# A change to a kernel

A Trainium2 kernel in Tile. Each change is traced through the code before it is run; then its result is given, and at the end why.

## The inputs

From the reference program:

~~~python
D_MODEL = 1024
BATCH = 1
SEQ = 256
DEPTH = 4
N_MIXERS = 3
MOBA_HEADS = 8
MOBA_HEAD_DIM = D_MODEL // MOBA_HEADS
MOBA_BLOCK = 256
MOBA_TOPK = 3
MOBA_Q_BLOCK = 64
SCONV_WIDTH = 3
GDN_HEADS = 8
GDN_HEAD_DIM = D_MODEL // GDN_HEADS
GDN_CONV_WIDTH = 4
GDN_CHUNK = 64
FFN_DIM = 2816
FFN_CONV_WIDTH = 3
NORM_EPS = 1e-6
NEG_INF = -1e30
N_MOBA = (DEPTH + 2) // 3
N_SCONV = (DEPTH + 1) // 3
N_GDN = DEPTH // 3
kernel_name = 'hybrid_moba_shortconv_gdn_convffn'
_drawn_inputs = setup_inputs
def setup_inputs(seed: int = 0) -> dict:
    key = jax.random.key(seed)
    ks = jax.random.split(key, 24)
    f32 = jnp.float32
    d = D_MODEL
    def dense(k, shape):
        return jax.random.normal(k, shape, f32) * (shape[-2] ** -0.5)
    def gain(k, shape):
        return 1.0 + 0.02 * jax.random.normal(k, shape, f32)
    def conv(k, shape):
        return jax.random.normal(k, shape, f32) * (shape[-2] ** -0.5)
    dt = jnp.exp(jax.random.uniform(ks[14], (N_GDN, GDN_HEADS), f32, math.log(1e-3), math.log(1e-1)))
    return {
        'x': jax.random.normal(ks[0], (BATCH, SEQ, d), f32),
        'mix_norm': gain(ks[1], (DEPTH, d)),
        'ffn_norm': gain(ks[2], (DEPTH, d)),
        'final_norm': gain(ks[3], (d,)),
        'moba_w_qkv': dense(ks[4], (N_MOBA, d, 3 * d)),
        'moba_w_o': dense(ks[5], (N_MOBA, d, d)),
        'sconv_w_in': dense(ks[6], (N_SCONV, d, 3 * d)),
        'sconv_conv': conv(ks[7], (N_SCONV, SCONV_WIDTH, d)),
        'sconv_w_out': dense(ks[8], (N_SCONV, d, d)),
        'gdn_w_in': dense(ks[9], (N_GDN, d, 4 * d + 2 * GDN_HEADS)),
        'gdn_conv': conv(ks[10], (N_GDN, GDN_CONV_WIDTH, 3 * d)),
        'gdn_a_log': jnp.log(jax.random.uniform(ks[11], (N_GDN, GDN_HEADS), f32, 1.0, 16.0)),
        'gdn_dt_bias': dt + jnp.log(-jnp.expm1(-dt)),
        'gdn_norm': gain(ks[12], (N_GDN, GDN_HEAD_DIM)),
        'gdn_w_o': dense(ks[13], (N_GDN, d, d)),
        'ffn_w_up': dense(ks[15], (DEPTH, d, 2 * FFN_DIM)),
        'ffn_conv': conv(ks[16], (DEPTH, FFN_CONV_WIDTH, 2 * FFN_DIM)),
        'ffn_w_down': dense(ks[17], (DEPTH, FFN_DIM, d)),
    }
def setup_inputs(seed=0):
    import zlib
    import numpy as np
    out = dict(_drawn_inputs(seed))
    spreads = {}
    factors = {}
    for name, (base, spread) in spreads.items():
        noise = np.random.default_rng([zlib.crc32(name.encode()), seed]).standard_normal(out[name].shape)
        drawn = base * np.exp(spread * noise) if base else spread * noise
        out[name] = jnp.asarray(drawn.astype(out[name].dtype))
    for name, factor in factors.items():
        out[name] = (out[name] * factor).astype(out[name].dtype)
    return out
~~~

## The kernel

This version passes the check below. Parts that the changes do not touch are left out, as marked.

~~~python
from contextlib import ExitStack
import numpy as np
import concourse.bass as bass
import concourse.tile as tile
from concourse import mybir
from concourse._compat import with_exitstack
F32 = mybir.dt.float32
F32R = mybir.dt.float32r
AF = mybir.ActivationFunctionType
ALU = mybir.AluOpType
PSUM = bass.MemoryType.PSUM
P = 128
D = 1024
T = 256
DEPTH = 4
KB = D // P
H = 8
FFN = 2816
FB = FFN // P
EPS = 1e-6
CH = 8
CW = CH * P
N_MOBA, N_SCONV, N_GDN = 2, 1, 1
G_H = 4
BLK = 32
NB = 5
NM = 6
GDN_FILL = "k0 k1 k2 k3 z0 z1 z2 z3 v0 v1 q0 q1 v2 v3 q2 q3"
WARM = 5
OUT = [slice(0, 1), slice(1, 3), slice(3, 5), slice(5, 7), slice(7, 8)]
TILE = 0.327
LAG = 1.75
L_HEAD, L_SOFTMAX, L_TURN, L_MIX, L_READY = 3.5, 9.0, 1.0, 2.5, 0.5
L_GATES, L_DECAYS, L_KEYS, L_QK, L_V, L_BLOCKS, L_JOIN, L_XI, L_OUT = 6.0, 3.0, 3.5, 7.0, 7.0, 10.0, 9.0, 2.0, 1.5
PV_MIX = 0
PV_FFN = PV_MIX + DEPTH * KB
PV_FIN = PV_FFN + DEPTH * KB
PV_SC = PV_FIN + KB
PV_GC = PV_SC + 3 * KB
PV_FC = PV_GC + 4 * 3 * KB
PV_GN = PV_FC + DEPTH * 3 * 2 * FB
PV_N = PV_GN + 1
C_ID = 0
C_ONE = C_ID + P
C_BASE = C_ONE + P
C_TRI = C_BASE + 3 * P
C_NEG = C_TRI + P
C_ST = C_NEG + P
C_N = C_ST + 2 * H
def constants():
    i = np.arange(P)
    c = np.zeros((P, C_N), np.float32)
    c[:, C_ID:C_ID + P] = np.eye(P)
    c[:, C_ONE:C_ONE + P] = 1.0
    dist0 = i[:, None] - i[None, :]
    dist1 = P + i[:, None] - np.arange(2 * P)[None, :]
    base = np.concatenate([dist0, dist1], 1).astype(np.float32)
    c[:, C_BASE:C_BASE + 3 * P] = np.where(base >= 0, base, 1e33)
    c[:, C_TRI:C_TRI + P] = i[:, None] <= i[None, :]
    c[:, C_NEG:C_NEG + P] = np.where(i[None, :] >= i[:, None], 0.0, -1e30)
    c[:, C_ST:C_ST + 2 * H] = i[:, None] % (2 * H) == np.arange(2 * H)[None, :]
    return c
def plan(n_k, *cuts):
    return [(g, ks) for groups, cut in cuts for ks in (range(cut), range(cut, n_k)) for g in groups if ks]
PAIRS = [(n, n + 1) for n in range(0, KB, 2)]
PLAN_ALL = plan(KB, (PAIRS, KB))
PLAN_HALVES = plan(KB, (PAIRS, KB // 2))
PLAN_DOWN = plan(FB, (PAIRS[:2], FB - 5), (PAIRS[2:3], FB), ([(KB - 2,), (KB - 1,)], FB))
QK_GROUPS = [(0, 1)] + [(h,) for h in range(2, H)]
class Stream:
    RAW, AHEAD, FINE = 4, 5, 4
    def __init__(self, nc, pool, dram, n):
        self.nc, self.pool, self.dram, self.n = nc, pool, dram, n
        self.raw, self.parts = {}, {}
        self.loaded = self.split = self.piece = 0
        self.at = 0
        self.later = []
    def pieces(self, c):
        n = 2 if c < self.FINE else 1
        return [slice(i * CW // n, (i + 1) * CW // n) for i in range(n)]
    def load_piece(self):
        c = self.loaded
        if c < self.n:
            if self.piece == 0:
                self.raw[c] = self.pool.tile([P, CW], F32, name="wraw", bufs=self.RAW)
            s = self.pieces(c)[self.piece]
            self.nc.sync.dma_start(out=self.raw[c][:, s], in_=self.dram[c][:, s])
            self.piece += 1
            if self.piece == len(self.pieces(c)):
                self.loaded, self.piece = c + 1, 0
                if c >= 8 and self.later:
                    out, src = self.later.pop(0)
                    self.nc.sync.dma_start(out=out, in_=src)
    def load(self):
        c = self.loaded
        while self.loaded == c and c < self.n:
            self.load_piece()
    def convert(self):
        c = self.split
        if c < self.n:
# ... lines 101 to 103 left out
            hi = self.pool.tile([P, CW], F32R, name="whi", bufs=self.AHEAD + 1)
            lo = self.pool.tile([P, CW], F32R, name="wlo", bufs=self.AHEAD + 1)
# ... lines 106 to 111 left out
    def take(self, n=1):
        c, o = divmod(self.at, CH)
        if o == 0:
            self.parts.pop(c - 1, None)
            while self.split < min(self.n, c + self.AHEAD):
                self.convert()
        self.at += n
        hi, lo = self.parts[c]
        s = slice(o * P, (o + n) * P)
        return hi[:, s], lo[:, s]
class Weave:
    def __init__(self):
        self.t, self.done, self.steps = 0.0, {}, []
    def set(self, name, lag=0.0):
        self.done[name] = self.t + lag
    def add(self, step):
        self.steps.append([self.t, step])
    def due(self, at):
        return max((self.done.get(n, 1e9) for n in at), default=self.t) if isinstance(at, tuple) else at
    def pump(self):
        while True:
            step = next((s for s in self.steps if self.due(s[0]) <= self.t), None)
            if step is None:
                return
            try:
                cost, wait = next(step[1])
                self.t += cost
                step[0] = wait if isinstance(wait, tuple) else self.t + wait
            except StopIteration:
                self.steps.remove(step)
    def until(self, at):
        while self.due(at) > self.t:
            self.t = min([self.due(at)] + [self.due(s[0]) for s in self.steps])
            assert self.t < 1e9, (at, [s[0] for s in self.steps])
            self.pump()
    def run(self, fill):
        for f in fill:
            if isinstance(f, tuple):
                self.until(f)
            else:
                self.t += f
            self.pump()
        while self.steps:
            self.until(min(self.due(s[0]) for s in self.steps))
            self.pump()
@with_exitstack
def trunk(ctx: ExitStack, tc: tile.TileContext, xT, wstream, pvec, cst, wba, hv, out):
    nc = tc.nc
    V, S, G = nc.vector, nc.scalar, nc.gpsimd
    keep = ctx.enter_context(tc.tile_pool(name="keep", bufs=1))
    wpool = ctx.enter_context(tc.tile_pool(name="wpool", bufs=1))
    psum = ctx.enter_context(tc.tile_pool(name="psum", bufs=1, space=PSUM))
    tmp = ctx.enter_context(tc.tile_pool(name="tmp", bufs=2))
    x = keep.tile([P, KB, T], F32, name="x")
    xht = keep.tile([P, KB, T], F32R, name="xh")
    xlt = keep.tile([P, KB, T], F32R, name="xl")
    xh, xl = [[z[:, k, :] for k in range(KB)] for z in (xht, xlt)]
    pv = keep.tile([P, PV_N], F32, name="pv")
    cs = keep.tile([P, C_N], F32, name="cs")
    xg = []
    half8 = keep.tile([P, 2, 2 * H], F32, name="half8")
    V.memset(half8[:, 0], -0.5)
    V.memset(half8[:, 1], 0.5)
    warm = keep.tile([P, 2 * H], F32, name="warm")
    S.activation(warm, half8[:, 0], AF.Square)
    ws = Stream(nc, wpool, wstream, wstream.shape[0])
    nc.sync.dma_start(out=pv[:, :PV_SC], in_=pvec[:, :PV_SC])
    for k in range(KB):
        nc.sync.dma_start(out=x[:, k], in_=xT[:, k])
        ws.load_piece()
    nc.sync.dma_start(out=cs[:, :C_TRI], in_=cst[:, :C_TRI])
    ws.later = [(pv[:, PV_SC:], pvec[:, PV_SC:]), (cs[:, C_TRI:], cst[:, C_TRI:])]
    class Tensor:
        last = None
        def matmul(self, *a, **k):
            self.last = nc.tensor.matmul(*a, **k)
        def transpose(self, *a, **k):
            self.last = nc.tensor.transpose(*a, **k)
    PE = Tensor()
    idle = keep.tile([P, T], F32, name="idle")
    V.memset(idle, 0.0)
    for _ in range(WARM):
        PE.matmul(psum.tile([P, 512], F32, name="sm", bufs=4)[:, :T], lhsT=idle[:, :P], rhs=idle,
                  start=True, stop=True)
    def after(inst):
        tc.add_manual_dep(inst.ins, PE.last.ins.name, mybir.DependencyInfo(
            mybir.DependencyClass.NoSync, mybir.DependencyReason.SCHED_ONLY), reason="a DMA's latency")
# ... lines 199 to 201 left out
    def bank(tag, bufs=4):
        return psum.tile([P, 512], F32, name=tag, bufs=bufs)
    def col(c):
        return pv[:, c:c + 1]
    sums = []
    def feed(n, gain, square=True):
        xn = x[:, n, :]
        if gain is not None:
            S.activation(xh[n], xn, AF.Copy, scale=col(gain + n))
            V.scalar_tensor_tensor(xl[n], xn, col(gain + n), xh[n].bitcast(F32),
                                   op0=ALU.mult, op1=ALU.subtract)
        if square:
            squares(n, KB - 1 if gain is None else KB)
        if gain is None:
            S.activation(xg[0][:, n, :], xn, AF.Copy, scale=col(PV_FIN + n))
    def squares(n, apart=KB):
        if n == 0:
            sums.clear()
        sq = tmp.tile([P, T], F32, name="sq", bufs=5)
        S.activation(sq, x[:, n, :], AF.Square)
        if 0 < n < apart:
            G.tensor_add(sums[0], sums[0], sq)
        else:
            sums.append(sq)
    wv = Weave()
    ctx.enter_context(tc.manual_schedule(engines={mybir.EngineType.PE}))
    class Norm:
        def steps(self, copy=True):
# ... lines 230 to 238 left out
            ms = tmp.tile([P, 2], F32, name="ms")
            V.tensor_scalar(ms, ps[:, 0:2], 1.0 / D, EPS, op0=ALU.mult, op1=ALU.add)
            self.rt = tmp.tile([P, 2], F32, name="rt")
# ... lines 242 to 248 left out
            if copy:
                self.rb = tmp.tile([P, T], F32, name="rb")
# ... lines 251 to 254 left out
    def product(ps, n, rh, rl):
        for k in range(n):
            wh, wl = ws.take()
            PE.matmul(ps, lhsT=wh, rhs=rh[k], start=(k == 0), stop=False, skip_group_check=True)
            PE.matmul(ps, lhsT=wh, rhs=rl[k], start=False, stop=False, skip_group_check=True)
            PE.matmul(ps, lhsT=wl, rhs=rh[k], start=False, stop=(k == n - 1), skip_group_check=True)
            yield TILE
    def products(pss, ks, n, rh, rl, width=2):
        for k in ks:
            for ps in pss:
                for g in range(width):
                    wh, wl = ws.take()
                    po = ps[:, g * T:(g + 1) * T]
                    first, last = k == 0 and g == 0, k == n - 1
                    PE.matmul(po, lhsT=wh, rhs=rh[k], start=first, stop=False, skip_group_check=True)
                    PE.matmul(po, lhsT=wh, rhs=rl[k], start=False, stop=False, skip_group_check=True)
                    PE.matmul(po, lhsT=wl, rhs=rh[k], start=False, stop=last, skip_group_check=True)
                yield width * TILE
    def pairs(z):
        return z.rearrange("p (g t) -> p g t", g=2)
    def residual(n_k, rh, rl, gain, order, needs=None):
        pss = {}
        for blocks, ks in order:
# ... lines 278 to 288 left out
    def split(dst_h, dst_l, src):
        S.copy(dst_h, src)
        V.tensor_sub(dst_l, src, dst_h.bitcast(F32))
    def conv(y, u, taps):
        S.activation(y, u, AF.Copy, scale=col(taps[0]))
        for d, c in enumerate(taps[1:], 1):
            V.scalar_tensor_tensor(y[:, d:], u[:, :T - d], col(c), y[:, d:], op0=ALU.mult, op1=ALU.add)
    def ffn(l, gain):
        base = PV_FC + l * 3 * 2 * FB
        nm = Norm()
        with tc.tile_pool(name=f"ffn{l}", bufs=1) as pool:
            ah = pool.tile([P, FB, T], F32R, name="ah")
            al = pool.tile([P, FB, T], F32R, name="al")
            def gate(j, ps):
                yield 0, ("norm",)
                u = pool.tile([P, 2, T], F32, name="u", bufs=2)
                V.tensor_mul(u, pairs(ps), nm.rb2)
                y = pool.tile([P, 2, T], F32, name="y", bufs=2)
                for g in range(2):
                    conv(y[:, g, :], u[:, g, :],
                         [base + k * 2 * FB + g * FB + j for k in (2, 1, 0)])
                S.activation(y[:, 0, :], y[:, 0, :], AF.Silu)
                a = pool.tile([P, T], F32, name="a", bufs=2)
                V.tensor_mul(a, y[:, 0, :], y[:, 1, :])
                split(ah[:, j, :], al[:, j, :], a)
            def fill():
                for j in range(FB):
                    ps = bank("mm")
                    yield from products([ps], range(KB), KB, xh, xl)
                    if j == 0:
                        wv.add(nm.steps())
                    wv.add(gate(j, ps))
                yield from residual(FB, [ah[:, j, :] for j in range(FB)], [al[:, j, :] for j in range(FB)],
                                    gain, PLAN_DOWN)
            wv.run(fill())
    def moba(gain):
        scale = P ** -0.5
        nm = Norm()
        with tc.tile_pool(name="moba", bufs=1) as pool:
            rq = pool.tile([P, 2, T], F32, name="rq")
            pT = pool.tile([P, H, 3, P], F32, name="pT")
            v = pool.tile([P, 2, D], F32, name="v")
            oh = pool.tile([P, H, T], F32R, name="oh")
            ol = pool.tile([P, H, T], F32R, name="ol")
            rows = (slice(0, P), slice(P, 3 * P))
            def head(h, ps):
# ... lines 335 to 338 left out
                qk = pool.tile([P, 2, T], F32, name="qk", bufs=2)
                V.tensor_mul(qk, pairs(ps), rq)
                nb = pool.tile([P, 3 * P], F32, name="nb", bufs=2)
# ... lines 342 to 346 left out
                p = pool.tile([P, 3 * P], F32, name="p", bufs=2)
                st = pool.tile([P, 6], F32, name="st", bufs=2)
# ... lines 349 to 401 left out
    def sconv(gain):
        nm = Norm()
        with tc.tile_pool(name="sconv", bufs=1) as pool:
            r2 = pool.tile([P, T], F32, name="r2")
            yh = pool.tile([P, KB, T], F32R, name="yh")
            yl = pool.tile([P, KB, T], F32R, name="yl")
            def gate(j, pcx, pb):
                yield 0, ("norm",)
                if j == 0:
                    V.tensor_mul(r2, nm.rb, nm.rb)
                c = pool.tile([P, T], F32, name="c", bufs=2)
                V.tensor_mul(c, pcx[:, :T], r2)
                V.tensor_mul(c, c, pcx[:, T:])
                y = pool.tile([P, T], F32, name="y", bufs=2)
                conv(y, c, [PV_SC + k * KB + j for k in (2, 1, 0)])
                V.tensor_mul(y, y, nm.rb)
                V.tensor_mul(y, y, pb[:, :T])
                split(yh[:, j, :], yl[:, j, :], y)
            def fill():
                for j in range(KB):
                    pcx, pb = bank("mm"), bank("mm")
                    yield from products([pcx], range(KB), KB, xh, xl)
                    if j == 0:
                        wv.add(nm.steps())
                    yield from product(pb[:, :T], KB, xh, xl)
                    wv.add(gate(j, pcx, pb))
                yield from residual(KB, [yh[:, j, :] for j in range(KB)], [yl[:, j, :] for j in range(KB)], gain,
                                    PLAN_ALL)
            wv.run(fill())
    def gdn(gain):
        nm = Norm()
        NS = 2 * H
        NQ = P // BLK
        with tc.tile_pool(name="gdn", bufs=1) as pool, \
                tc.tile_pool(name="gdn_dram", bufs=1, space=bass.MemoryType.DRAM) as dram:
            wb = pool.tile([P, KB, 2 * H], F32, name="wb")
            hp = pool.tile([P, 2 * H], F32, name="hp")
            nc.sync.dma_start(out=wb, in_=wba)
            nc.sync.dma_start(out=hp, in_=hv)
            ws2 = pool.tile([P, KB, 4 * H], F32R, name="ws2")
            S.copy(ws2[:, :, :2 * H], wb)
            V.tensor_sub(ws2[:, :, 2 * H:], wb, ws2[:, :, :2 * H].bitcast(F32))
            bt = pool.tile([P, 2, H], F32, name="bt")
            g = pool.tile([P, 2, H], F32, name="g")
            gc = pool.tile([P, 3, H], F32, name="gc")
            dl = pool.tile([P, H], F32, name="dl")
            eg = pool.tile([P, H], F32, name="eg")
            neg = pool.tile([P, H], F32, name="neg")
            ln = pool.tile([P, 2, NS], F32, name="ln")
            le = pool.tile([P, 2, NS], F32, name="le")
            rn = pool.tile([P, 2, NS], F32, name="rn")
            sk = pool.tile([P, NS], F32, name="sk")
            sw = pool.tile([P, H], F32, name="sw")
            qq, kk = [pool.tile([P, H, T], F32, name=n) for n in ("qq", "kk")]
            kt = pool.tile([P, H, P], F32, name="kt")
            def big(dt=F32):
                return pool.tile([P, NS, P], dt, name="big", bufs=NB)
            def block():
                return pool.tile([P, 1024], F32, name="block", bufs=1)
            dt, aq = big(), big()
            o = {}
            def taps(q, h):
                return [PV_GC + k * 3 * KB + q * KB + h for k in (3, 2, 1, 0)]
            def gates():
                e = pool.tile([P, 2, H], F32, name="e")
                ea = pool.tile([P, H], F32, name="ea")
# ... lines 468 to 472 left out
                gs = pool.tile([4 * H, T], F32, name="gs")
                S.copy(gs, pg[:4 * H, :T])
                yield 0, LAG
                pba = bank("sm")
                for t in range(2):
                    PE.matmul(pba[:, t * 16:(t + 1) * 16], lhsT=gs[:, t * P:(t + 1) * P],
                              rhs=cs[:4 * H, C_ST:C_ST + 2 * H], start=True, stop=True)
                with tc.high_priority():
                    for t in range(2):
                        V.tensor_scalar(bt[:, t, :], pba[:, t * 16:t * 16 + H], nm.rt[:, t:t + 1], None,
                                        op0=ALU.mult)
                        V.scalar_tensor_tensor(g[:, t, :], pba[:, t * 16 + H:t * 16 + 16], nm.rt[:, t:t + 1],
                                               hp[:, H:], op0=ALU.mult, op1=ALU.add)
                    S.activation(bt, bt, AF.Exp, scale=-1.0)
                    S.activation(e, g, AF.Abs)
                    S.activation(e, e, AF.Exp, scale=-1.0)
                    S.activation(ea, hp[:, :H], AF.Exp)
                    S.activation(e, e, AF.Ln, bias=1.0)
                    V.scalar_tensor_tensor(g, g, 0.0, e, op0=ALU.max, op1=ALU.add)
                    V.scalar_tensor_tensor(g, g, -1.0, ea.unsqueeze(1).to_broadcast([P, 2, H]),
                                           op0=ALU.mult, op1=ALU.mult)
                    V.tensor_scalar(bt, bt, 1.0, None, op0=ALU.add)
                    V.reciprocal(bt, bt)
                yield 0.1, L_GATES
                pg = bank("sm")
                PE.matmul(pg[:, 0:2 * H], lhsT=tri, rhs=g.rearrange("p a b -> p (a b)"), start=True, stop=False,
# ... lines 499 to 501 left out
                with tc.high_priority():
                    V.tensor_copy(gc.rearrange("p a b -> p (a b)"), pg[:, :3 * H])
                yield 0.1, LAG
                for m0 in range(0, NS, 4):
                    pd = bank("sm")
                    for i in range(4):
                        h, t = divmod(m0 + i, 2)
                        PE.matmul(pd[:, i * P:(i + 1) * P], lhsT=g[:, t, h:h + 1].to_broadcast([P, P]),
                                  rhs=tri, start=True, stop=True)
                    with tc.high_priority():
                        for i in range(4):
                            h, t = divmod(m0 + i, 2)
                            V.scalar_tensor_tensor(dt[:, m0 + i, :], pd[:, i * P:(i + 1) * P],
                                                   gc[:, t, h:h + 1], cs[:, C_NEG:C_NEG + P],
                                                   op0=ALU.subtract, op1=ALU.add)
                    yield 0.9, 0
                with tc.high_priority():
# ... lines 519 to 522 left out
                    S.activation(eg, gc[:, 1, :], AF.Exp)
                    V.tensor_scalar(neg, eg, -1.0, None, op0=ALU.mult)
                wv.set("decays", L_DECAYS)
            def mixed(q, n, ps, y):
                u = pool.tile([P, 2, T], F32, name="u", bufs=4)
                V.tensor_mul(u, pairs(ps), nm.rb2)
                for i in range(2):
                    conv(y[:, i, :], u[:, i, :], taps(q, n + i))
            def keys(n, ps):
# ... lines 532 to 534 left out
                S.activation(y, y, AF.Silu)
                yield 0, L_QK
                yield 0, ("decays",)
                pk = bank("sm")
                for i in range(4):
                    h, ts = n + i // 2, slice(i % 2 * P, (i % 2 + 1) * P)
                    PE.matmul(pk[:, i * P:(i + 1) * P], lhsT=kk[:, h, ts], rhs=kk[:, h, ts], start=True, stop=True)
                ms = slice(2 * n, 2 * n + 4)
                with tc.high_priority():
                    for i in range(4):
                        m = 2 * n + i
                        jk = pool.tile([P, P], F32, name="jk", bufs=1)
                        V.tensor_tensor_reduce(out=jk, in0=pk[:, i * P:(i + 1) * P], in1=ident, scale=1.0, scalar=0.0,
                                               op0=ALU.mult, op1=ALU.add, accum_out=ln[:, 1, m:m + 1])
                    V.tensor_scalar(le[:, 1, ms], ln[:, 1, ms], EPS, None, op0=ALU.add)
                    V.reciprocal(sk[:, ms], le[:, 1, ms])
                    s2 = sk[:, ms].rearrange("p (a t) -> p t a", t=2)
                    V.tensor_mul(s2, s2, bt[:, :, n:n + 2])
                    V.tensor_mul(sw[:, n:n + 2], s2[:, 0, :], dl[:, n:n + 2])
                    for i in range(4):
                        m = 2 * n + i
                        V.scalar_tensor_tensor(aq[:, m, :], pk[:, i * P:(i + 1) * P], sk[:, m:m + 1],
                                               dt[:, m, :], op0=ALU.mult, op1=ALU.mult)
                    for b in range(NQ):
                        bs = slice(b * BLK, (b + 1) * BLK)
                        with nc.allow_non_contiguous_dma(reason="32 values of a block's row"):
                            nc.sync.dma_start(out=o["d1"][b, ms].rearrange("m j c -> j m c"), in_=aq[bs, ms, bs])
                wv.set(f"k{n}", LAG)
                yield 0.9, L_KEYS
                pt = bank("sm")
                for i in range(2):
                    PE.transpose(pt[:, i * P:(i + 1) * P], kk[:, n + i, :P], ident)
                for i in range(2):
                    S.activation(kt[:, n + i, :], pt[:, i * P:(i + 1) * P], AF.Copy, scale=sw[:, n + i:n + i + 1])
                yield 0.22, 0
            def queries(n, ps):
                yield 0, ("norm",)
                y = qq[:, n:n + 2, :]
                mixed(0, n, ps, y)
                S.activation(y, y, AF.Silu)
                yield 0, L_QK
                if n == 0:
                    o["aq"] = big()
                pk, pt = bank("sm"), bank("sm")
                for i in range(4):
                    h, ts = n + i // 2, slice(i % 2 * P, (i % 2 + 1) * P)
                    PE.matmul(pk[:, i * P:(i + 1) * P], lhsT=kk[:, h, ts], rhs=qq[:, h, ts], start=True, stop=True)
                for i in range(4):
                    h, ts = n + i // 2, slice(i % 2 * P, (i % 2 + 1) * P)
                    PE.transpose(pt[:, i * P:(i + 1) * P], qq[:, h, ts], ident)
                for i in range(4):
                    m = 2 * n + i
                    V.scalar_tensor_tensor(o["aq"][:, m, :], pk[:, i * P:(i + 1) * P], sk[:, m:m + 1],
                                           dt[:, m, :], op0=ALU.mult, op1=ALU.mult)
                    jk = pool.tile([P, P], F32, name="jq", bufs=1)
                    S.activation(jk, pt[:, i * P:(i + 1) * P], AF.Square, accum_out=ln[:, 0, m:m + 1])
                if n == H - 2:
                    V.tensor_scalar(le[:, 0, :], ln[:, 0, :], EPS, float(P), op0=ALU.add, op1=ALU.mult)
                    G.tensor_tensor(rn[:, 0, :], le[:, 0, :], half8[:, 0, :], op=ALU.pow)
                wv.set(f"q{n}", LAG)
                yield 1.35, 0
            def values(n, ps):
                yield 0, ("norm",)
                y = pool.tile([P, 2, T], F32, name="u", bufs=4)
                mixed(2, n, ps, y)
                S.activation(y, y, AF.Silu)
                yield 0, L_V
                yield 0, ("lengths",)
                if n == 0:
                    o["r"] = big().rearrange("p (t a) i -> p t a i", t=2)
                pt = bank("sm")
                for i in range(4):
                    q, t = divmod(i, 2)
                    PE.transpose(pt[:, i * P:(i + 1) * P], y[:, q, t * P:(t + 1) * P], ident)
                for i in range(4):
                    q, t = divmod(i, 2)
                    m = 2 * (n + q) + t
                    S.activation(o["r"][:, t, n + q, :], pt[:, i * P:(i + 1) * P], AF.Copy, scale=rn[:, 1, m:m + 1])
                wv.set(f"v{n}", LAG)
                yield 0.44, 0
            zs, yhs, yls = {}, {}, {}
            def gate(n, ps):
                yield 0, ("norm",)
                z = zs[n] = pool.tile([P, 2, T], F32, name="z", bufs=4)
                V.tensor_mul(z, pairs(ps), nm.rb2)
                S.activation(z, z, AF.Silu)
                wv.set(f"z{n}")
            def invert():
                bl = block().rearrange("p (j c) -> p j c", j=BLK)
                xb = pool.tile([P, BLK // 2, BLK], F32, name="xb")
                xm = pool.tile([P, P + 8], F32, name="xm")
                xt = o["xt"] = big()
                G.memset(xb, 0.0)
                for s in range(2):
                    G.memset(xb[s * 64:(s + 1) * 64].rearrange("p j i -> p (j i)")[:, s::BLK + 2], 1.0)
                G.memset(xt, 0.0)
                yield 0, tuple(f"k{n}" for n in range(0, H, 2))
                G.tensor_tensor(rn[:, 1, :], le[:, 1, :], half8[:, 1, :], op=ALU.pow)
                wv.set("lengths", 2 * LAG)
                for s in range(2):
                    (G if s else nc.sync).dma_start(out=bl[s * 64:(s + 1) * 64], in_=o["d1"].rearrange("b m j c -> (b m) j c"))
                yield 0, L_BLOCKS
                busy = 0.0
                for k in range(BLK - 1):
                    n, r = k // 2 + 1, BLK - 1 - k
                    m = xm[:, :n * r].rearrange("p (n r) -> p n r", n=n)
                    first = V.tensor_mul(m, xb[:, :n, k:k + 1].to_broadcast([P, n, r]),
                                         bl[:, k:k + 1, k + 1:].to_broadcast([P, n, r]))
                    if busy == 0:
                        after(first)
                    V.tensor_sub(xb[:, :n, k + 1:], xb[:, :n, k + 1:], m)
                    busy += 2 * (0.16 + n * r / 960)
                    if busy > 1.2 or k == BLK - 2:
                        yield 0, 1.8 * busy
                        busy = 0.0
                d2 = dram.tile([2, NQ, NS, BLK // 2, BLK], F32, name="d2")
                nc.sync.dma_start(out=d2.rearrange("s b m i c -> (s b m) i c"), in_=xb)
                x2 = pool.tile([P, NS, BLK], F32, name="x2")
                with nc.allow_non_contiguous_dma(reason="32 values of a block's row"):
                    for b in (0, 2, 1, 3):
                        for s in range(2):
                            (G if s else nc.sync).dma_start(
                                out=xt[b * BLK + s:(b + 1) * BLK:2, :, b * BLK:(b + 1) * BLK],
                                in_=d2[s, b].rearrange("m i c -> i m c"))
                yield 0, L_JOIN
                xi = block()[:64].rearrange("p (m i) -> p m i", m=NS)
                with tc.high_priority():
                    after(G.memset(xi, 0.0))
                    for b in (0, 2, 1):
                        bs = slice(b * BLK, (b + 1) * BLK)
                        V.transpose(x2[bs] if b == 2 else xi[bs, :, bs], xt[bs, :, bs])
                yield 0, L_XI
                yield from join_half(BLK, (0, 64), (0,), lambda r, m: xi[r, m, r] if r.start == 0 else x2[r, m, :],
                                     lambda r, m: xt[r, m, r], xi, xt)
                yield from join_half(64, (0,), (), lambda r, m: xi[:, m, :], lambda r, m: xt[r, m, r], xi, xt)
                wv.set("inverse", LAG)
            def join_half(n, starts, lower, xi_of, xt_of, xi, xt):
                w = 512 // n
                groups = [range(m, min(m + w, NS)) for m in range(0, NS, w)]
                cols = lambda z, m: z[m // w][:, m % w * n:(m % w + 1) * n]
                wide = lambda z, r: z[r, :].rearrange("p (m i) -> p m i", i=n)
                pp = [bank("sm") for _ in groups]
                pm = [pool.tile([P, w, n], F32, name="m4", bufs=NM) for _ in groups]
                for b in starts:
                    up, dn = slice(b, b + n), slice(b + n, b + 2 * n)
                    for gi, gr in enumerate(groups):
                        for m in gr:
                            PE.matmul(cols(pp, m)[dn], lhsT=aq[up, m, dn], rhs=xi_of(up, m), start=True, stop=True)
                        with tc.high_priority():
                            if b + gi == 0:
                                S.mul(pm[gi][dn], wide(pp[gi], dn), -1.0)
                            else:
                                V.tensor_scalar(pm[gi][dn], wide(pp[gi], dn), -1.0, None, op0=ALU.mult)
                yield 1.4 * len(starts) * n / 32, LAG
                pzt = [bank("sm") for _ in groups]
                for b in starts:
                    up, dn = slice(b, b + n), slice(b + n, b + 2 * n)
                    for gi, gr in enumerate(groups):
                        ms = slice(gr[0], gr[-1] + 1)
                        for m in gr:
                            PE.matmul(cols(pzt, m)[up], lhsT=pm[gi][dn, m % w, :], rhs=xt_of(dn, m), start=True, stop=True)
                        with tc.high_priority():
                            (S.copy if b + gi else V.tensor_copy)(xt[up, ms, dn], wide(pzt[gi], up))
                    if b in lower:
                        pz = [bank("sm") for _ in groups]
                        for gi, gr in enumerate(groups):
                            ms = slice(gr[0], gr[-1] + 1)
                            for m in gr:
                                PE.matmul(cols(pz, m)[dn], lhsT=xt_of(dn, m), rhs=pm[gi][dn, m % w, :], start=True, stop=True)
                            with tc.high_priority():
                                S.copy(xi[dn, ms, up], wide(pz[gi], dn))
                yield 1.4 * (len(starts) + len(lower)) * n / 32, LAG
            def m4():
                return pool.tile([P, G_H, P], F32, name="m4", bufs=NM)
            def heads(s, one):
                ps = bank("sm")
                for a in range(G_H):
                    one(ps[:, a * P:(a + 1) * P], G_H * s + a)
                return ps
            def solve(s, t):
                pw = heads(s, lambda p, h: PE.matmul(p, lhsT=o["xt"][:, 2 * h + t, :], rhs=o["r"][:, t, h, :],
                                                     start=True, stop=True))
                w = m4()
                S.copy(w.rearrange("p a i -> p (a i)"), pw)
                return w
            def scores(s, t, w):
                return heads(s, lambda p, h: PE.matmul(p, lhsT=o["aq"][:, 2 * h + t, :], rhs=w[:, h % G_H, :],
                                                       start=True, stop=True))
            def finish(s, t, ot):
                if "og" not in o:
                    o["og"] = big().rearrange("p (a t) i -> p a t i", t=2)
                f = pool.tile([P, 2, G_H], F32, name="f", bufs=4)
                rq = rn[:, 0, 2 * G_H * s + t:2 * G_H * (s + 1):2]
                for a in range(G_H):
                    jk = pool.tile([P, P], F32, name="jq", bufs=1)
                    S.activation(jk, ot[:, a, :], AF.Square, scale=rq[:, a:a + 1], accum_out=f[:, 0, a:a + 1])
                V.tensor_scalar(f[:, 0, :], f[:, 0, :], 1.0 / P, EPS, op0=ALU.mult, op1=ALU.add)
                G.tensor_tensor(f[:, 1, :], f[:, 0, :], half8[:, 0, :G_H], op=ALU.pow)
                V.tensor_mul(f[:, 1, :], f[:, 1, :], rq)
                on = m4()
                V.tensor_mul(on, ot, f[:, 1, :].unsqueeze(2).to_broadcast([P, G_H, P]))
                yield 0, 3 * LAG
                pt = heads(s, lambda p, h: PE.transpose(p, on[:, h % G_H, :], ident))
                S.copy(o["og"][:, G_H * s:G_H * (s + 1), t, :], pt.rearrange("p (a i) -> p a i", a=G_H))
                wv.set(f"f{s}{t}")
                yield 0.44, 0
            def chunks(s):
                hs = slice(G_H * s, G_H * (s + 1))
                four = lambda p: p.rearrange("p (a i) -> p a i", a=G_H)
                yield 0, ("inverse", f"v{G_H * s}", f"v{G_H * s + 2}")
                w = solve(s, 0)
                yield 0.87, LAG
                pst = heads(s, lambda p, h: PE.matmul(p, lhsT=kt[:, h, :], rhs=w[:, h % G_H, :], start=True, stop=True))
                st = m4()
                S.copy(st.rearrange("p a i -> p (a i)"), pst)
                yield 0.87, (f"q{G_H * s}", f"q{G_H * s + 2}")
                wv.add(finish(s, 0, four(scores(s, 0, w))))
                yield 0.87, LAG / 2
                ps = heads(s, lambda p, h: PE.matmul(p, lhsT=kk[:, h, P:], rhs=st[:, h % G_H, :], start=True, stop=True))
                for a in range(G_H):
                    h = G_H * s + a
                    V.scalar_tensor_tensor(o["r"][:, 1, h, :], ps[:, a * P:(a + 1) * P], neg[:, h:h + 1],
                                           o["r"][:, 1, h, :], op0=ALU.mult, op1=ALU.add)
                pq = heads(s, lambda p, h: PE.matmul(p, lhsT=qq[:, h, P:], rhs=st[:, h % G_H, :], start=True, stop=True))
                qs = m4()
                V.tensor_mul(qs, four(pq), eg[:, hs].unsqueeze(2).to_broadcast([P, G_H, P]))
                yield 1.74, LAG
                w = solve(s, 1)
                yield 0.87, LAG
                po = scores(s, 1, w)
                V.tensor_add(qs, qs, four(po))
                yield 0.87, LAG
                yield from finish(s, 1, qs)
                for n in range(G_H * s, G_H * (s + 1), 2):
# ... lines 769 to 771 left out
                    yh, yl = [y[:, q, n % G_H:n % G_H + 2, :] for q in range(2)]
                    for i in range(2):
                        yhs[n + i], yls[n + i] = yh[:, i, :], yl[:, i, :]
                    z = zs.pop(n)
                    V.scalar_tensor_tensor(z, o["og"][:, n:n + 2].rearrange("p a t i -> p a (t i)"), col(PV_GN), z,
                                           op0=ALU.mult, op1=ALU.mult)
                    split(yh, yl, z)
                wv.set(f"o{s}", L_OUT)
            def fill():
                for n in list(wv.done):
                    if n != "norm":
                        wv.done.pop(n)
                o["d1"] = dram.tile([NQ, NS, BLK, BLK], F32, name="d1")
                for job in GDN_FILL.split():
                    ps = bank("mm")
                    yield from products([ps], range(KB), KB, xh, xl)
                    n = 2 * int(job[1:])
                    if job == "k0":
                        wv.add(nm.steps())
                        wv.add(gates())
                        wv.add(invert())
                        for s in range(2):
                            wv.add(chunks(s))
                    wv.add({"k": keys, "q": queries, "v": values, "z": gate}[job[0]](n, ps))
                yield from residual(KB, yhs, yls, gain, PLAN_HALVES, {0: ("o0",), KB // 2: ("o1",)})
            wv.run(fill())
# ... lines 798 to 800 left out
    for l in range(DEPTH):
        kind = l % 3
        subs.append((lambda g, l=l, kind=kind: moba(g) if kind == 0 else sconv(g) if kind == 1
                     else gdn(g), PV_FFN + l * KB))
        subs.append((lambda g, l=l: ffn(l, g), PV_MIX + (l + 1) * KB if l + 1 < DEPTH else None))
    for f, g in subs:
        if g is None:
            fin = ctx.enter_context(tc.tile_pool(name="fin", bufs=1))
            xg.append(fin.tile([P, KB, T], F32, name="xg"))
        f(g)
    nm = Norm()
    wv.add(nm.steps(copy=False))
    wv.run([])
    for i, n in enumerate(OUT):
        o = xg[0][:, n, :]
        V.tensor_mul(o, o, nm.rb.unsqueeze(1).to_broadcast([P, n.stop - n.start, T]))
        (nc.scalar if i % 2 else nc.sync).dma_start(out=out[:, n], in_=o)
def tiles(w, cols):
    k = w.shape[0] // P
    t = w.reshape(k, P, w.shape[1] // P, P).transpose(2, 0, 1, 3)
    return t[np.asarray(cols)].reshape(-1, P, P)
def turns(t, n, g):
    return t.reshape(-1, g, n, P, P).transpose(0, 2, 1, 3, 4)
def planned(w, order):
    t = tiles(w, range(KB)).reshape(KB, -1, P, P)
    return np.concatenate([t[list(g), ks.start:ks.stop].swapaxes(0, 1).reshape(-1, P, P) for g, ks in order])
def pack(t):
    return t.reshape(-1, CH, P, P).transpose(0, 2, 1, 3).reshape(-1, P, CW)
def layout(a):
    a = {k: np.asarray(v) for k, v in a.items()}
    parts = []
    n_of = [0, 0, 0]
    for l in range(DEPTH):
# ... lines 834 to 836 left out
        if kind == 0:
            w = a["moba_w_qkv"][j]
            qk = [turns(tiles(w, [c for h in hs for c in (h, H + h)]), KB, 2 * len(hs)) for hs in QK_GROUPS]
            parts.append(pack(np.concatenate([t.reshape(-1, P, P) for t in qk])))
            v = w[:, 2 * D:].reshape(KB, P, 2, 4, P).transpose(2, 0, 3, 1, 4).reshape(-1, P, P)
            parts.append(pack(v))
            parts.append(pack(planned(a["moba_w_o"][j], PLAN_HALVES)))
        elif kind == 1:
            w = a["sconv_w_in"][j]
            cx = turns(tiles(w, [c for i in range(KB) for c in (KB + i, 2 * KB + i)]), KB, 2)
            b = tiles(w, range(KB)).reshape(KB, KB, P, P)
            parts.append(pack(np.concatenate([cx.reshape(KB, 2 * KB, P, P), b], 1)))
            parts.append(pack(planned(a["sconv_w_out"][j], PLAN_ALL)))
        else:
            w = a["gdn_w_in"][j][:, :4 * D]
            cols = []
            for job in GDN_FILL.split():
                n = "qkvz".index(job[0]) * H + 2 * int(job[1:])
                cols += [n, n + 1]
# ... lines 856 to 859 left out
    cols = lambda z: z.reshape(-1, P).T
    pvec = np.concatenate([cols(a[k]) for k in ("mix_norm", "ffn_norm", "final_norm", "sconv_conv",
                                                "gdn_conv", "ffn_conv", "gdn_norm")], 1)
    return {
        "xT": np.ascontiguousarray(a["x"][0].T.reshape(KB, P, T).transpose(1, 0, 2)),
        "wstream": np.concatenate(parts, 0),
        "pvec": np.ascontiguousarray(pvec),
        "cst": constants(),
        "wba": np.ascontiguousarray(a["gdn_w_in"][0][:, 4 * D:].reshape(KB, P, 2 * H).transpose(1, 0, 2)),
        "hv": np.ascontiguousarray(np.broadcast_to(
            np.concatenate([a["gdn_a_log"][0], a["gdn_dt_bias"][0]])[None], (P, 2 * H))),
    }
def kernel(**inputs):
# ... lines 873 to 876 left out
    args = [nc.dram_tensor(n, v.shape, mybir.dt.from_np(v.dtype), kind="ExternalInput").ap()
            for n, v in arrays.items()]
    args.append(nc.dram_tensor("out", (P, KB, T), F32, kind="ExternalOutput").ap())
# ... lines 880 to 882 left out
    got = r.results[0]["out"]
    return np.ascontiguousarray(got.transpose(1, 0, 2).reshape(D, T).T)[None]
~~~

## The check

Each version is built for the chip and then run in the instruction-level simulator with its race detector on. The run must end, and the outputs must be finite and agree with the reference within bounds. A version can fail by a data race, a semaphore race, a deadlock, NaN or inf, wrong values, a read of memory that it has not written, or a refusal by the build. The simulator fills memory that was never written with NaN and refuses most reads of bytes that still belong to an earlier tile. Tile gives a tile its slot at its first write; tiles of one tag take their slots in the order in which the code first writes them, while other ready work may be reordered; a deadlock over slots is found when the kernel is built.

## Change 1, to the kernel above

~~~diff
--- before.py
+++ after.py
@@ -25,13 +25,13 @@
 BLK = 32
 NB = 5
 NM = 6
-GDN_FILL = "k0 k1 k2 k3 z0 z1 z2 z3 v0 v1 q0 q1 v2 v3 q2 q3"
+GDN_FILL = "k0 k1 k2 k3 z0 v0 z1 z2 v1 z3 q0 q1 v2 v3 q2 q3"
 WARM = 5
 OUT = [slice(0, 1), slice(1, 3), slice(3, 5), slice(5, 7), slice(7, 8)]
 TILE = 0.327
 LAG = 1.75
 L_HEAD, L_SOFTMAX, L_TURN, L_MIX, L_READY = 3.5, 9.0, 1.0, 2.5, 0.5
-L_GATES, L_DECAYS, L_KEYS, L_QK, L_V, L_BLOCKS, L_JOIN, L_XI, L_OUT = 6.0, 3.0, 3.5, 7.0, 7.0, 10.0, 9.0, 2.0, 1.5
+L_GATES, L_DECAYS, L_KEYS, L_QK, L_V, L_BLOCKS, L_JOIN, L_XI, L_OUT = 6.0, 3.0, 3.5, 6.5, 7.0, 7.0, 9.0, 2.0, 1.5
 PV_MIX = 0
 PV_FFN = PV_MIX + DEPTH * KB
 PV_FIN = PV_FFN + DEPTH * KB
@@ -46,7 +46,8 @@
 C_TRI = C_BASE + 3 * P
 C_NEG = C_TRI + P
 C_ST = C_NEG + P
-C_N = C_ST + 2 * H
+C_EO = C_ST + 2 * H
+C_N = C_EO + 2
 def constants():
     i = np.arange(P)
     c = np.zeros((P, C_N), np.float32)
@@ -59,6 +60,7 @@
     c[:, C_TRI:C_TRI + P] = i[:, None] <= i[None, :]
     c[:, C_NEG:C_NEG + P] = np.where(i[None, :] >= i[:, None], 0.0, -1e30)
     c[:, C_ST:C_ST + 2 * H] = i[:, None] % (2 * H) == np.arange(2 * H)[None, :]
+    c[:, C_EO:C_EO + 2] = i[:, None] % 2 == np.arange(2)[None, :]
     return c
 def plan(n_k, *cuts):
     return [(g, ks) for groups, cut in cuts for ks in (range(cut), range(cut, n_k)) for g in groups if ks]
@@ -558,7 +560,9 @@
                     for b in range(NQ):
                         bs = slice(b * BLK, (b + 1) * BLK)
                         with nc.allow_non_contiguous_dma(reason="32 values of a block's row"):
-                            nc.sync.dma_start(out=o["d1"][b, ms].rearrange("m j c -> j m c"), in_=aq[bs, ms, bs])
+                            nc.sync.dma_start(out=o["d1"][ms, b].rearrange("m j c -> j m c"), in_=aq[bs, ms, bs])
+                    G.dma_start(out=o["bl"][2 * NQ * ms.start:2 * NQ * ms.stop], in_=o["d1"][ms].rearrange(
+                        "m b j c -> (m b) (j c)").unsqueeze(1).to_broadcast([4 * NQ, 2, BLK * BLK]))
                 wv.set(f"k{n}", LAG)
                 yield 0.9, L_KEYS
                 pt = bank("sm")
@@ -588,9 +592,9 @@
                                            dt[:, m, :], op0=ALU.mult, op1=ALU.mult)
                     jk = pool.tile([P, P], F32, name="jq", bufs=1)
                     S.activation(jk, pt[:, i * P:(i + 1) * P], AF.Square, accum_out=ln[:, 0, m:m + 1])
-                if n == H - 2:
-                    V.tensor_scalar(le[:, 0, :], ln[:, 0, :], EPS, float(P), op0=ALU.add, op1=ALU.mult)
-                    G.tensor_tensor(rn[:, 0, :], le[:, 0, :], half8[:, 0, :], op=ALU.pow)
+                ms = slice(2 * n, 2 * n + 4)
+                V.tensor_scalar(le[:, 0, ms], ln[:, 0, ms], EPS, float(P), op0=ALU.add, op1=ALU.mult)
+                G.tensor_tensor(rn[:, 0, ms], le[:, 0, ms], half8[:, 0, :4], op=ALU.pow)
                 wv.set(f"q{n}", LAG)
                 yield 1.35, 0
             def values(n, ps):
@@ -620,19 +624,18 @@
                 S.activation(z, z, AF.Silu)
                 wv.set(f"z{n}")
             def invert():
-                bl = block().rearrange("p (j c) -> p j c", j=BLK)
+                bl = o["bl"].rearrange("p (j c) -> p j c", j=BLK)
                 xb = pool.tile([P, BLK // 2, BLK], F32, name="xb")
                 xm = pool.tile([P, P + 8], F32, name="xm")
                 xt = o["xt"] = big()
                 G.memset(xb, 0.0)
                 for s in range(2):
-                    G.memset(xb[s * 64:(s + 1) * 64].rearrange("p j i -> p (j i)")[:, s::BLK + 2], 1.0)
+                    G.tensor_copy(xb.rearrange("p j i -> p (j i)")[:, s::BLK + 2],
+                                  cs[:, C_EO + s:C_EO + s + 1].to_broadcast([P, BLK // 2]))
                 G.memset(xt, 0.0)
                 yield 0, tuple(f"k{n}" for n in range(0, H, 2))
                 G.tensor_tensor(rn[:, 1, :], le[:, 1, :], half8[:, 1, :], op=ALU.pow)
                 wv.set("lengths", 2 * LAG)
-                for s in range(2):
-                    (G if s else nc.sync).dma_start(out=bl[s * 64:(s + 1) * 64], in_=o["d1"].rearrange("b m j c -> (b m) j c"))
                 yield 0, L_BLOCKS
                 busy = 0.0
                 for k in range(BLK - 1):
@@ -645,17 +648,17 @@
                     V.tensor_sub(xb[:, :n, k + 1:], xb[:, :n, k + 1:], m)
                     busy += 2 * (0.16 + n * r / 960)
                     if busy > 1.2 or k == BLK - 2:
-                        yield 0, 1.8 * busy
+                        yield 0, 1.25 * busy
                         busy = 0.0
-                d2 = dram.tile([2, NQ, NS, BLK // 2, BLK], F32, name="d2")
-                nc.sync.dma_start(out=d2.rearrange("s b m i c -> (s b m) i c"), in_=xb)
+                d2 = dram.tile([NS, NQ, 2, BLK // 2, BLK], F32, name="d2")
+                nc.sync.dma_start(out=d2.rearrange("m b s i c -> (m b s) i c"), in_=xb)
                 x2 = pool.tile([P, NS, BLK], F32, name="x2")
                 with nc.allow_non_contiguous_dma(reason="32 values of a block's row"):
                     for b in (0, 2, 1, 3):
                         for s in range(2):
                             (G if s else nc.sync).dma_start(
                                 out=xt[b * BLK + s:(b + 1) * BLK:2, :, b * BLK:(b + 1) * BLK],
-                                in_=d2[s, b].rearrange("m i c -> i m c"))
+                                in_=d2[:, b, s].rearrange("m i c -> i m c"))
                 yield 0, L_JOIN
                 xi = block()[:64].rearrange("p (m i) -> p m i", m=NS)
                 with tc.high_priority():
@@ -685,7 +688,7 @@
                                 S.mul(pm[gi][dn], wide(pp[gi], dn), -1.0)
                             else:
                                 V.tensor_scalar(pm[gi][dn], wide(pp[gi], dn), -1.0, None, op0=ALU.mult)
-                yield 1.4 * len(starts) * n / 32, LAG
+                yield 1.05 * len(starts) * n / 32, LAG
                 pzt = [bank("sm") for _ in groups]
                 for b in starts:
                     up, dn = slice(b, b + n), slice(b + n, b + 2 * n)
@@ -703,7 +706,7 @@
                                 PE.matmul(cols(pz, m)[dn], lhsT=xt_of(dn, m), rhs=pm[gi][dn, m % w, :], start=True, stop=True)
                             with tc.high_priority():
                                 S.copy(xi[dn, ms, up], wide(pz[gi], dn))
-                yield 1.4 * (len(starts) + len(lower)) * n / 32, LAG
+                yield 1.05 * (len(starts) + len(lower)) * n / 32, LAG
             def m4():
                 return pool.tile([P, G_H, P], F32, name="m4", bufs=NM)
             def heads(s, one):
@@ -781,7 +784,7 @@
                 for n in list(wv.done):
                     if n != "norm":
                         wv.done.pop(n)
-                o["d1"] = dram.tile([NQ, NS, BLK, BLK], F32, name="d1")
+                o["d1"], o["bl"] = dram.tile([NS, NQ, BLK, BLK], F32, name="d1"), block()
                 for job in GDN_FILL.split():
                     ps = bank("mm")
                     yield from products([ps], range(KB), KB, xh, xl)
~~~

### Trace

1. The diff, in its order.
- `GDN_FILL`: `v0` moves before `z1`, `v1` before `z3`. Affects weight packing, the program order, and the tags `u`, `z`, `big`.
- `L_QK` 7 to 6.5, `L_BLOCKS` 10 to 7: Weave times only.
- `C_EO`, `C_N`: two more columns of `cs`.
- `keys`: `d1` becomes [NS, NQ, 32, 32]; a new GpSimd DMA fills 32 partitions of `o["bl"]`.
- `queries`: `le[:, 0]` and `rn[:, 0]` are made four columns per call.
- `invert`: `bl` comes from `o`, the ones of `xb` come from `cs`, the two old loads of `bl` go, and `d2` is reordered.
- `1.8 * busy` to 1.25, and 1.4 to 1.05 in `join_half`: Weave times only.
- `fill`: `d1` and `bl` are created together.

2. Weights. `layout` builds `cols` with `for job in GDN_FILL.split()`, and `fill` walks the same string. Each job is still two column blocks, so stream and consumer move together. Index: `n = "qkvz".index(job[0]) * H + 2 * int(job[1:])` does not depend on position. This closes.

3. Constants. `C_EO = C_ST + 16`, two columns, 8 bytes per partition more. `ws.later` loads `cs[:, C_TRI:]` from `cst[:, C_TRI:]`, whose width is `C_N`, so the new columns arrive with `C_ST`. They are requested after weight chunk 8, long before gdn, and the DMA that writes them precedes the read in program order. Column s holds 1 where p % 2 == s.

4. `d1` and `bl` indices. First call, n = 0: `ms` = 0:4. `d1[ms, b]` is [4,32,32], viewed as j m c [32,4,32], equal to `aq[bs, ms, bs]`. The load writes `bl[0:32]`: 2·4·0 to 2·4·4. Its source is `d1[0:4]` as [16,1024], then [16,2,1024] with a zero step. Source order is (m b), s, so partition p = 8m + 2b + s. Middle, n = 4: `ms` 8:12, partitions 64:96. Last, n = 6: `ms` 12:16, partitions 96:128. All 128 rows are covered and none twice. A repeated source is allowed; the destination names each element once.

5. Does the build take that DMA, with out [32,1024] and in [16,2,1024]? Both hold 32768 elements in the same order, and the destination keeps its partition in dim 0, as the Trainium skill requires of an SBUF-side DMA pattern. Other printed DMAs have equal shapes on both sides. Nothing printed shows a shape test in `dma_start`; the Trainium skill does not say. This stays as a residual risk of refusal. The source is DRAM, so its zero step in dim 1 is no partition step.

6. Order around that DMA. Four sync DMAs write `d1[ms, b]`, then GpSimd's DMA reads `d1[ms]`. The Trainium skill says that queues do not order dependent DMAs and that the completion semaphore does; `d1` is a tracked tile of a DRAM pool, so the overlap yields that wait. The first reader of `bl` is `V.tensor_mul(m, xb[...], bl[...])`, traced after `yield 0, tuple(f"k{n}" ...)`, and each `k{n}` is set after its load is traced. So all four loads precede it in program order and are waited on. The removed loads take no hand-written wait with them.

7. Slot of `block`, bufs=1. `o["bl"]` is first written in `keys(0)`; `xi = block()[:64]` is first written by the memset after the elimination loop. Every read of `bl` is in that loop, before the memset. No later read of `bl` exists, so the second tile can get the slot. `o["bl"]` is created in `fill` before the first job, while `invert()` runs its first line only when pumped. The name exists.

8. `xb`. `xb` is [P,16,32], flat 512. `[:, 0::34]` gives 0, 34, ..., 510: 16 elements; `[:, 1::34]` gives 1, ..., 511: 16. Row k, column 2k + s. The copied value is 1 where p % 2 == s, else 0, so partition p starts with its rows 2k + (p % 2), matching p = 8m + 2b + s. Copy shapes are [P,16] against [P,1] broadcast to [P,16], SBUF to SBUF on GpSimd, all fp32. The zero memset before it is on the same engine, whose consecutive instructions are no barrier between cores, but each core touches its own 16 partitions and Tile tracks the overwrite.

9. `d2`. `"m b s i c -> (m b s) i c"` gives [128,16,32], equal to `xb` and in the same partition order. `d2[:, b, s]` is [16,16,32], m i c, viewed as i m c. The destination `xt[b*32+s:(b+1)*32:2, :, ...]` is [16,16,32], row i = original row 2i + s. First b=0,s=0 and last b=3,s=1 (rows 97..127) both agree.

10. `rn[:, 0, ms]`. Call n writes columns 2n..2n+3; `ln[:, 0, m]` for those four is written just above by `accum_out`. `half8[:, 0, :4]` is [P,4], -0.5. `finish(0, ...)` reads columns t, t+2, ..., within 0..7, after `("q0", "q2")`. `finish(1, ...)` reads 8..15 after `q4`, `q6`. With faster inversion chunk 0 may run before the last query job, and the old whole-row write at n = 6 would then have come too late. The new split makes the earlier read sound.

11. Does the earlier run exhaust `big` (NB=5)? First writes: `dt`, `aq`, `xt`, `r`, `o["aq"]`; `og` is sixth. Estimate: a job is 8·0.654 = 5.2; `k6` is near 29, elimination starts near 36, lasts about 1.25·15.6 = 19.5, then 9 + 2 and the joins reach about 77. `og` may be written near 88, before the last `queries` reads `dt`. Must `og` take `dt`'s slot? Tile allocates from a pool of free slots, and `aq`'s last reads are the `join_half` matmuls, before `wv.set("inverse", LAG)`, hence before any `chunks` work. `og` can take `aq`'s slot, so no wait on a later instruction arises.

12. `u` with 4 slots: can `values` hold `y` too long? `lengths` is due near 29 + 3.5 = 33; `v0` ends near 31 and its transposes come after 7 more, so it waits on nothing unresolved. The worst pair is `v2`, `v3` jobs: two `y` held, two slots for `mixed`. No cycle. `z` still has four tiles in four slots.

13. `m4` (NM=6) and PSUM `sm` (4). The joins use two `pp` and two `pzt` groups at n = 64, each evacuated in program order. Chunk 1 still waits for `v4`, `v6`, after chunk 0 can start, so live `m4` tiles stay within about six: chunk 0's `qs`, `w` and `on` tiles and chunk 1's `w`, `st`. Changed costs reorder traced work; data dependencies still follow the names where a name guards them.

14. Weighing. Indices, layouts, constants, first writes and slots all agree. The riskiest new access is the GpSimd load of `bl`: its contents are closed by the (m b s) order in both `bl` and `d2`, and its timing by the `k{n}` waits before the loop. What remains is a possible refusal of its unequal shapes, and the slot estimate of step 11. The forecast is a pass, with refusal by the build as the leading alternative.

Verdict before the run: it passes the check (chance of passing: 73 in 100).

### Result

The version passed the check.

## Why change 1 passed

A near version read memory that it had not written, or went out of bounds:

~~~text
RuntimeError: Attempt to read data for sbuf tensor rn_7249 (id: 873) accessed memory that's potentially conflicting with
  - ah_4855 (line 302, id: 585)
~~~

From that version to this one:

~~~diff
--- before.py
+++ after.py
@@ -593,7 +593,7 @@
                     jk = pool.tile([P, P], F32, name="jq", bufs=1)
                     S.activation(jk, pt[:, i * P:(i + 1) * P], AF.Square, accum_out=ln[:, 0, m:m + 1])
-                if n == H - 2:
-                    V.tensor_scalar(le[:, 0, :], ln[:, 0, :], EPS, float(P), op0=ALU.add, op1=ALU.mult)
-                    G.tensor_tensor(rn[:, 0, :], le[:, 0, :], half8[:, 0, :], op=ALU.pow)
+                ms = slice(2 * n, 2 * n + 4)
+                V.tensor_scalar(le[:, 0, ms], ln[:, 0, ms], EPS, float(P), op0=ALU.add, op1=ALU.mult)
+                G.tensor_tensor(rn[:, 0, ms], le[:, 0, ms], half8[:, 0, :4], op=ALU.pow)
                 wv.set(f"q{n}", LAG)
                 yield 1.35, 0
@@ -649,5 +649,5 @@
                     busy += 2 * (0.16 + n * r / 960)
                     if busy > 1.2 or k == BLK - 2:
-                        yield 0, 1.5 * busy
+                        yield 0, 1.25 * busy
                         busy = 0.0
                 d2 = dram.tile([NS, NQ, 2, BLK // 2, BLK], F32, name="d2")
@@ -689,5 +689,5 @@
                             else:
                                 V.tensor_scalar(pm[gi][dn], wide(pp[gi], dn), -1.0, None, op0=ALU.mult)
-                yield 1.4 * len(starts) * n / 32, LAG
+                yield 1.05 * len(starts) * n / 32, LAG
                 pzt = [bank("sm") for _ in groups]
                 for b in starts:
@@ -707,5 +707,5 @@
                             with tc.high_priority():
                                 S.copy(xi[dn, ms, up], wide(pz[gi], dn))
-                yield 1.4 * (len(starts) + len(lower)) * n / 32, LAG
+                yield 1.05 * (len(starts) + len(lower)) * n / 32, LAG
             def m4():
                 return pool.tile([P, G_H, P], F32, name="m4", bufs=NM)
~~~

The pass depends most on who writes `rn[:, 0]` before `finish` reads it. `chunks(0)` starts `finish(0, ...)` once `inverse`, `v0`, `v2`, `q0` and `q2` are set. Jobs `v2`, `v3`, `q2` and `q3` may still be ahead. `finish(0, ...)` uses `rq = rn[:, 0, 2 * G_H * s + t:2 * G_H * (s + 1):2]` as an activation scale; with `s` = 0 that is columns 0 to 7 over both `t`.

In the passing version each `queries(n)` writes `rn[:, 0, ms]`, four columns, before `wv.set(f"q{n}", LAG)`. So `q0` and `q2` cover columns 0 to 7, and `q4` and `q6` cover 8 to 15 for chunk 1.

The near version wrote the whole row only under `if n == H - 2`, in job `q3`. Its run refused a read of `rn_7249` as conflicting with `ah_4855`, an earlier ffn tile. The message does not give the column or instruction; likely it is the `scale=rq` read. `rn[:, 1]` is written before `lengths`, in both versions. The passing version's Weave times are shorter than the near version's, which tends to bring `finish` forward, so they are not the cure.

The rule comes from the code and the check: where neither job order nor a Weave time keeps the writes ahead, the names that a step waits on must not all be set before every byte that it reads is written. The kernel before the change had the same late write; its slower `1.8 * busy` and `L_BLOCKS` of 10 likely kept `finish` behind it.

On a chip. No chip run of this version is shown, and a pass in the simulator leaves that open.

The trace in hindsight. The forecast was right, and step 10 decided it: it gives the columns, the `q` names and why the old write came too late.

Step 11 is false in its numbers. "1.25·15.6": the n·r terms sum to 2856, so busy totals 2·(4.96 + 2.975) = 15.87, giving 19.8. "reach about 77": 36 + 19.8 + 11 is about 67, and the joins add 9.45 of cost and four `LAG`, 7.0, so about 83, and `og` follows near 94, not 88. "`k6` is near 29" also leaves out the costs that `pump` adds to the clock, such as the 5.55 that `gates` yields before `decays`, so the 36 and the 83 are likely low as well. "First writes: dt, aq, xt" is not the order: `G.memset(xt, 0.0)` stands before `invert`'s first yield, while `dt` is written after several in `gates`.

The pass settles step 5's shape doubt and step 11's slots for this build. Step 13's "within about six" was a guess.

To carry over. When a change lets a scheduled consumer run earlier, check that the names it waits on, taken together, are set only after every column it reads has been written, not merely after some columns of that tile, or that job order or a Weave time still keeps the writes ahead.
